# A change to a kernel

A Trainium2 kernel in raw Bass. Each change is traced through the code before it is run; then its result is given, and at the end why.

## The inputs

From the reference program:

~~~python
D_MODEL = 1024
BATCH = 1
SEQ = 256
DEPTH = 2
DEC_BATCH = 8
DEC_SEQ = 8
PAST_LEN = 256
PAGE_SIZE = 128
N_A_LAYERS = DEPTH // 2
N_B_LAYERS = DEPTH - N_A_LAYERS
A_HEADS = 8
A_DV = D_MODEL // A_HEADS
A_DK = A_DV // 2
A_HK = A_HEADS * A_DK
A_HV = A_HEADS * A_DV
A_PROJ = 2 * A_HK + 2 * A_HV + 2 * A_HEADS
MLSTM_CHUNK = 64
B_HEADS = 8
B_HD = D_MODEL // B_HEADS
B_HW = B_HEADS * B_HD
MOBA_BLOCK = 256
MOBA_TOPK = 3
PROMPT_Q_BLOCK = 16
D_FF = 2816
EPS = 1e-6
kernel_name = "yoco_mlstm_moba_macaron_step"
F32 = jnp.float32
_drawn_inputs = setup_inputs
def setup_inputs(seed: int = 0) -> dict:
    key = jax.random.key(seed)
    ks = jax.random.split(key, 24)
    n_pages = PAST_LEN // PAGE_SIZE
    n_pool = (DEC_BATCH * n_pages * 5) // 4
    nrm = jax.random.normal
    x_prompt = nrm(ks[0], (BATCH, SEQ, D_MODEL), F32)
    x_sample = nrm(ks[1], (DEC_BATCH, DEC_SEQ, D_MODEL), F32)
    state_c = 0.1 * nrm(ks[2], (N_A_LAYERS, DEC_BATCH, A_HEADS, A_DK, A_DV), F32)
    state_n = 0.1 * nrm(ks[3], (N_A_LAYERS, DEC_BATCH, A_HEADS, A_DK), F32)
    state_m = 0.5 * nrm(ks[4], (N_A_LAYERS, DEC_BATCH, A_HEADS), F32)
    cache_k = nrm(ks[5], (n_pool, PAGE_SIZE, B_HEADS, B_HD), F32)
    cache_v = nrm(ks[6], (n_pool, PAGE_SIZE, B_HEADS, B_HD), F32)
    page_table = jax.random.permutation(ks[7], n_pool)[:DEC_BATCH * n_pages].reshape(DEC_BATCH, n_pages).astype(jnp.int32)
    g_norm = 1.0 + 0.02 * nrm(ks[8], (DEPTH, 3, D_MODEL), F32)
    w_ffn_in = nrm(ks[9], (DEPTH, 2, D_MODEL, 2 * D_FF), F32) * D_MODEL ** -0.5
    w_ffn_out = nrm(ks[10], (DEPTH, 2, D_FF, D_MODEL), F32) * D_FF ** -0.5
    w_in_a = nrm(ks[11], (N_A_LAYERS, D_MODEL, A_PROJ), F32) * D_MODEL ** -0.5
    b_gate_a = jnp.concatenate([0.1 * nrm(ks[12], (N_A_LAYERS, A_HEADS), F32),
                                3.0 + 0.1 * nrm(ks[13], (N_A_LAYERS, A_HEADS), F32)], axis=-1)
    g_head_a = 1.0 + 0.02 * nrm(ks[14], (N_A_LAYERS, A_HV), F32)
    w_out_a = nrm(ks[15], (N_A_LAYERS, A_HV, D_MODEL), F32) * A_HV ** -0.5
    g_kv = 1.0 + 0.02 * nrm(ks[16], (D_MODEL,), F32)
    w_kv = nrm(ks[17], (D_MODEL, 2 * B_HW), F32) * D_MODEL ** -0.5
    w_q_b = nrm(ks[18], (N_B_LAYERS, D_MODEL, B_HW), F32) * D_MODEL ** -0.5
    w_out_b = nrm(ks[19], (N_B_LAYERS, B_HW, D_MODEL), F32) * B_HW ** -0.5
    g_final = 1.0 + 0.02 * nrm(ks[20], (D_MODEL,), F32)
    return {"x_prompt": x_prompt, "x_sample": x_sample, "state_c": state_c, "state_n": state_n,
            "state_m": state_m, "cache_k": cache_k, "cache_v": cache_v, "page_table": page_table,
            "g_norm": g_norm, "w_ffn_in": w_ffn_in, "w_ffn_out": w_ffn_out, "w_in_a": w_in_a,
            "b_gate_a": b_gate_a, "g_head_a": g_head_a, "w_out_a": w_out_a, "g_kv": g_kv,
            "w_kv": w_kv, "w_q_b": w_q_b, "w_out_b": w_out_b, "g_final": g_final}
def setup_inputs(seed=0):
    import zlib
    import numpy as np
    out = dict(_drawn_inputs(seed))
    spreads = {}
    factors = {'g_head_a': 5.491, 'g_kv': 8.074, 'g_final': 8.649}
    for name, (base, spread) in spreads.items():
        noise = np.random.default_rng([zlib.crc32(name.encode()), seed]).standard_normal(out[name].shape)
        drawn = base * np.exp(spread * noise) if base else spread * noise
        out[name] = __import__('jax').numpy.asarray(drawn.astype(out[name].dtype))
    for name, factor in factors.items():
        out[name] = (out[name] * factor).astype(out[name].dtype)
    return out
~~~

## The kernel

This version passes the check below. Parts that the changes do not touch are left out, as marked.

~~~python
from contextlib import ExitStack
import concourse.bass as bass
from concourse import mybir
D = 1024
KT = D // 128
TP, NB, TS = 256, 8, 8
NS = NB * TS
T = TP + NS
FF = 2816
FK = FF // 128
HALF = FK // 2
H = 8
# ... lines 13 to 18 left out
PAIR = 2 * KT * 128
# ... lines 20 to 34 left out
        self.eng, self.sem, self.n = eng, sem, 0
# ... lines 36 to 39 left out
def trunk_program(nc, w_in, w_out, w_a, w_oa, w_kv, w_q, w_ob, w_gate, x_in, par_in, con_in, row_in,
                  c0_in, kc_in, vc_in, pt_in,
                  y_out, k_out, v_out, cp_out, cs_out, m_out):
# ... lines 43 to 46 left out
    with ctx:
        def sb(name, shape, dt=f32, where=ctx):
            return where.enter_context(nc.sbuf_tensor(name, shape, dt))
        def sem(name):
            return ctx.enter_context(nc.semaphore(name))
        raw = sb("raw", [128, RAW, PAIR])
        w_hi = sb("w_hi", [128, 2, PAIR], f32r)
# ... lines 54 to 63 left out
        root, sqsum = norm_room[:, 0:T], norm_room[:, T:2 * T]
# ... lines 65 to 86 left out
        with ExitStack() as ov:
# ... lines 88 to 118 left out
            with ExitStack() as own:
                f_hi = sb("f_hi", [128, FK, T], f32r, own)
# ... lines 121 to 135 left out
        bank = [ctx.enter_context(nc.psum_tensor(f"bank{i}", [128, 512], f32)) for i in range(8)]
# ... lines 137 to 161 left out
        IN_RING = [c for c in range(CACHE) if c not in ROOM]
        room_loaded = [sem(f"cache_room_loaded{i}") for i in range(EARLY)]
        pair_free = sem("pair_banks_evacuated")
        gate_ready = sem("gate_scaled")
        silu_ready = sem("silu_done")
        hid_ready = sem("hidden_done")
        hid_hi = sem("hidden_hi_done")
        hid_lo = sem("hidden_lo_done")
        x_ready = sem("x_chunk_ready")
        hh_done = sem("h_hi_done")
        hl_done = sem("h_lo_done")
        sq_done = sem("squares_done")
        sum_done = sem("square_sum_done")
        ssq_done = sem("square_total_done")
        root_done = sem("root_done")
        rms_done = sem("rms_done")
        ones_set = sem("ones_set")
        ffn_first = sem("second_ffn_unit_first_half_lo_done")
        FFN_BEGUN = 3
        tot_hi = sem("square_sum_hi_done")
        tot_lo = sem("square_sum_lo_done")
        s_dve = sem("vector_steps")
        s_act = sem("scalar_steps")
        s_out = sem("outputs_stored")
        s_y = sem("y_stored")
# ... lines 187 to 192 stand in the diff
        cp_out_s = sem("prompt_state_stored")
        gates_mm = sem("gates_multiplied")
        wg_zero = sem("gate_weight_pads_zeroed")
        wg_hi_done = sem("gate_weight_hi_done")
        wg_lo_done = sem("gate_weight_lo_done")
        g_low = sem("low_gate_products_copied")
        abs_done = sem("gate_abs_done")
        ln_done = sem("gate_log_done")
        dm_done = sem("m0_minus_m_done")
        mt_done = sem("m_rows_done")
        aw_done = sem("key_weight_rows_done")
        rows_a = sem("rows_by_vector_done")
        rows_b = sem("rows_by_scalar_done")
        rows_t = sem("rows_transposed")
        cols_done = sem("columns_done")
        ac_done = sem("carry_factors_done")
        acb_mm = sem("carry_factors_spread")
        o_even = sem("output_gate_even_chunk_multiplied")
        o_kept = sem("output_gate_chunk_kept")
        tanh_done = sem("output_gate_tanh_done")
        half_gain = sem("head_gains_halved")
        hs_done = sem("sample_parts_gathered")
        rcol_root = sem("token_roots_done")
        rcol_done = sem("token_factors_done")
        v_mm = sem("value_tile_multiplied")
# ... lines 218 to 266 left out
        sm_hi = sem("sample_outputs_hi")
        sm_lo = sem("sample_outputs_lo")
        FFN_UNITS = FK + 2 * KT
        U_FFN = [0, 0, 0, 0]
        at = 0
        U_FFN[0] = at; at += FFN_UNITS
        U_A = at; at += QKV_UNITS + O_UNITS
        U_OA = at; at += 4
        U_FFN[1] = at; at += FFN_UNITS
        U_KV = at; at += 8
        U_FFN[2] = at; at += FFN_UNITS
        U_Q = at; at += 4
        U_OB = at; at += 4
        U_FFN[3] = at; at += FFN_UNITS
        U_END = at
        RING_CACHE = len(IN_RING)
        ORDER = (0, 2, 1, 3)
        V_BANKS = [[bank[i][:, :] for i in b] for b in ((4, 5, 6), (0, 1, 4), (4, 5, 6), (2, 3, 7))]
        V_LAST = (U_A + 3, U_A + 5, U_KV + 5, U_KV + 7)
        P_A = FK
        P_OA = P_A + 4
        P_KV = P_OA + FK
        P_Q = P_KV + 4 + FK
        P_OB = P_Q + 4
        P_FFN = [0, P_OA, P_KV + 4, P_OB]
# ... lines 292 to 298 stand in the diff
            return raw[:, 0, 512 * q:512 * q + 512].rearrange("p (c k x) -> p c k x", c=2, k=2)
        sq_room = k_all
        def gate_part(q, at):
            return wg_hl[:, 128 * q + at:128 * q + at + 64].rearrange("p (f k x) -> p k f x", f=2, k=4)
        def gate_weights(q):
            return wg[:, 4 * q:4 * q + 4, :].rearrange("p k (f x) -> p k f x", x=8)[:, :, 0:5:4, :]
        block = ctx.enter_context(nc.Block())
        def out_bank(h):
            return bank[7] if h < H - 1 else bank[3]
        def cached_at(r):
            i = r - U_OB - 1
            return IN_RING[i] if 0 <= i < RING_CACHE else None
        def unit_at(r):
            return r if r <= U_OB else r - RING_CACHE
        def loads_after(r):
            return sum(16 if cached_at(q) is None else 16 * NPG for q in range(r % RAW, r + 1, RAW))
        def raw_of(n):
            return n if n <= U_OB else n + RING_CACHE
        def raw_of_cache(c):
            return U_OB + 1 + IN_RING.index(c)
        def room_loads(c):
            return 16 * NPG * (1 if c < NB else 2)
        def width(n):
            return OUTU if any(f + FK <= n < f + FFN_UNITS for f in U_FFN) else PAIR
        @block.sync
        def _(sp):
            def slot_free(r):
                before = r - RAW
                if before >= 0 and cached_at(before) is None:
                    sp.wait_ge(lo_done, unit_at(before) + 1)
                elif before >= 0:
                    sp.wait_ge(kv_used, cached_at(before) + 1)
            def load(r, src, w):
                slot_free(r)
                sp.dma_start(raw[:, r % RAW, 0:w], src).then_inc(loaded[r % RAW], 16)
            def ffn(f):
                base = raw_of(U_FFN[f])
                for k in range(RAW):
                    if f == 0 and k == 0:
                        for q in range(4):
                            sp.dma_start(raw[:, 0, 512 * q:512 * q + 512], w_in[0, 0][:, 512 * q:512 * q + 512]
                                         ).then_inc(w0_piece[q] if q < 3 else loaded[0], 16)
                            if q == 0:
                                sp.dma_start(par[:, :], par_in).then_inc(s_par, 16)
                            sp.dma_start(x[:, 2 * q:2 * q + 2, :], x_in[:, 2 * q:2 * q + 2, :]).then_inc(s_x[q], 16)
                        continue
                    if f == 0 and k == 1:
                        half = PAIR // 2
                        sp.dma_start(raw[:, 1, 0:half], w_in[0, 1][:, 0:half]).then_inc(w1_half, 16)
                        sp.dma_start(raw[:, 1, half:PAIR], w_in[0, 1][:, half:PAIR]).then_inc(loaded[1], 16)
                        continue
                    load(base + k, w_in[f, k], PAIR)
                    if f == 0 and k == 2:
                        sp.dma_start(con[:, :], con_in).then_inc(s_con, 16)
                        sp.dma_start(row[:, :], row_in).then_inc(s_con, 16)
                        sp.dma_start(wg[:, :, :], w_gate).then_inc(s_con, 16)
                        sp.dma_start(pages[:, :], pt_in).then_inc(s_pg, 16)
                with sp.Fori(0, (FK - RAW) // RAW) as i:
                    for j in range(RAW):
                        sp.wait_ge(lo_done, i * RAW + (U_FFN[f] + j + 1))
                        sp.dma_start(raw[:, (base + j) % RAW, 0:PAIR],
# ... lines 360 to 377 left out
            sp.wait_ge(s_pg, 16)
            def page_of(c, j):
                at = NPG * (c % NB) + j
                page = sp.value_load(pages[0:1, at:at + 1], min_val=0, max_val=kc_in.shape[0] - 1)
                return (kc_in if c < NB else vc_in)[bass.ds(page, 1), :, :].rearrange("a p c -> p (a c)")
            def load_cache(c):
                r = raw_of_cache(c)
                slot_free(r)
                for j in range(NPG):
                    sp.dma_start(raw[:, r % RAW, j * 1024:j * 1024 + 1024], page_of(c, j)
                                 ).then_inc(loaded[r % RAW], 16)
            sp.wait_ge(unit_done, U_Q)
            def load_room(c, j):
                sp.dma_start(rooms[ROOM[c]][j], page_of(c, j)).then_inc(room_loaded[ROOM[c]], 16)
            load_room(4, 0)
            load_room(4, 1)
            load_room(5, 0)
            load_room(5, 1)
            load_room(6, 0)
            load_cache(0)
            sp.wait_ge(rms_done, 5)
            load_room(6, 1)
            for c in range(1, CACHE):
                if c not in ROOM:
                    load_cache(c)
                elif c >= NB:
                    sp.wait_ge(kv_used, c - NB + 2)
                    for j in range(NPG):
                        load_room(c, j)
            for k in range(1, 4):
                load(raw_of(U_OB + k), w_ob[k], PAIR)
            ffn(3)
# ... lines 410 to 416 stand in the diff
        @block.tensor
        def _(pe):
            def passes(out, wh, wl, mh, ml, first, last):
                pe.matmul(out, wh, mh, start=first, stop=False)
                pe.matmul(out, wh, ml, start=False, stop=False)
                return pe.matmul(out, wl, mh, start=False, stop=last)
            def chunk(out, s, c, first=0):
                for kt in range(first, KT):
                    mm = chunk_part(out, s, c, kt)
                return mm
            def chunk_part(out, s, c, kt):
                w = (c * KT + kt) * 128
                return passes(out, w_hi[:, s, w:w + 128], w_lo[:, s, w:w + 128],
                              h_hi[:, kt, :], h_lo[:, kt, :], kt == 0, kt == KT - 1)
            def split_at_kt(count):
                return lambda kt: pe.wait_ge(hl_done, count + kt + 1)
            def pair_unit(n, p, n_at, p_at, h_wait=None, between=None, added=None, last_of_h=False, begun=0):
                pe.wait_ge(lo_done, n + 1)
                if added:
                    pe.wait_ge(x_ready, added)
                elif p_at >= 2:
                    pe.wait_ge(pair_free, p - 1)
                b = 2 * (p_at % 2)
                if h_wait is None and not last_of_h:
                    chunk(bank[b][:, 0:T], n_at % 2, 0, begun)
# ... lines 442 to 496 left out
            def ffn(f, h_wait, between, behind=None, values=0):
# ... lines 498 to 517 left out
                def out_chunk(m, m_at, wait_hidden):
# ... lines 519 to 521 left out
                    for part in range(2):
                        pe.wait_ge(lo_done, m * 2 + (u + FK + part + 1))
                        s = (u + FK + part) % 2
                        for kt in range(HALF):
# ... lines 526 to 528 left out
                            mm = passes(out, w_hi[:, s, kt * 128:kt * 128 + 128],
                                        w_lo[:, s, kt * 128:kt * 128 + 128],
                                        f_hi[:, g, :], f_lo[:, g, :], g == 0, g == FK - 1)
# ... lines 532 to 540 left out
            def value_tile(s, kt, t, out):
                w = (kt % 4) * 512
                wh, wl = w_hi[:, s, w:w + 512], w_lo[:, s, w:w + 512]
# ... lines 544 to 873 left out
            for h in range(H - 1):
                if h == 1:
                    pe.wait_ge(qa_sp, 4)
                cache_unit(2 * h + 2)
                if h in (2, 4):
                    turn_probs(h - 1)
                if h == 0:
                    cache_unit(3)
                prompt_turn(h)
                if h + 2 < H:
                    prompt_scores(h + 2)
                if h > 0:
                    cache_unit(2 * h + 3)
                if h == H - 2:
                    prompt_turn(H - 1)
                prompt_outputs(h)
                if h in (1, 3):
                    turn_probs(h - 1)
                if h == 5:
                    turn_early_outputs()
            turn_late_outputs(0)
            turn_late_outputs(1)
            prompt_outputs(H - 1)
            def attended_at_kt(kt):
                pe.wait_ge(pr_lo, kt + 1)
# ... lines 899 to 904 stand in the diff
                mm = pe.matmul(bank[6][:, 320 + t:321 + t], norm_room[:, T + 128 * t:T + 128 * t + 128], ones[:, 0:1],
                               start=(t == 0), stop=False, skip_group_check=True)
            mm.then_inc(tok_first, 1)
            pe.wait_ge(sq_done, KT * 6)
            for t in range(3):
# ... lines 910 to 915 stand in the diff
                mm = pe.matmul(bank[7][:, 128 * t:128 * t + n], rcol[0:n, t:t + 1].to_broadcast([n, 128]),
                               ident[0:n, 0:n], start=True, stop=True)
            mm.then_inc(y_factor, 1)
        @block.scalar
        def _(sc):
            chain = Chain(sc, s_act)
            def split(n, n_at, r_val):
                for part in range(2):
                    split_half(n, n_at, r_val, part)
            def split_half(n, n_at, r_val, part):
                w = width(n_at) // 2
                if part == 0:
                    sc.wait_ge(loaded[raw_of(n_at) % RAW], r_val)
                    if n_at >= 2:
                        sc.wait_ge(unit_done, n - 1)
                sc.activation(w_hi[:, n_at % 2, part * w:part * w + w],
                              raw[:, raw_of(n_at) % RAW, part * w:part * w + w], ACT.Copy).then_inc(hi_done, 1)
            def split_at(n):
                if n < U_END:
                    split(n, n, loads_after(raw_of(n)))
            def update(j, m, norm, xr):
                sc.wait_ge(*xr)
                if norm is not None:
                    h_split(m, norm)
                square(j, m)
# ... lines 941 to 949 left out
            def h_split(m, norm):
                sc.activation(h_hi[:, m, :], x[:, m, :], ACT.Copy,
                              scale=par[:, P_G + KT * norm + m:P_G + KT * norm + m + 1]).then_inc(hh_done, 1)
            def root_of(j):
                if j >= 1:
                    sc.wait_ge(sum_done, KT * j)
                    sc.activation(sq_hi, sqsum, ACT.Copy).then_inc(tot_hi, 1)
                sc.wait_ge(ssq_done, j + 1)
                if j >= 1:
                    sc.wait_ge(rms_done, j)
                sc.activation(root[:, :], bank[6][:, 0:T], ACT.Sqrt, bias=epsc[:, 0:1], scale=1.0 / D
                              ).then_inc(root_done, 1)
            def hidden(f, k, k_at):
                c = k + FK * f
                sc.wait_ge(gate_ready, c + 1)
                sc.activation(act[:, k_at % 2, :], gate[:, k_at % 2, :], ACT.Silu).then_inc(silu_ready, 1)
                sc.wait_ge(hid_ready, c + 1)
                dst = f_hi[:, k, :] if isinstance(k, int) else \
                    f_hi[:, bass.ds(k, 1), :].rearrange("p a t -> p (a t)")
                sc.activation(dst, up[:, k_at % 2, :], ACT.Copy).then_inc(hid_hi, 1)
            def ffn(f, j_out, norm, post, xbase):
                u = U_FFN[f]
                post()
                with sc.Fori(1 if f == 0 else 0, (FK - 2) // 4) as i:
                    for j in range(1, 5):
                        n = u + j + 1
                        split(i * 4 + n, n, i * 16 + loads_after(raw_of(n)))
                        hidden(f, i * 4 + (j - 1), j - 1)
                split_at(u + FK)
                hidden(f, FK - 2, FK - 2)
                split_at(u + FK + 1)
                hidden(f, FK - 1, FK - 1)
                split_at(u + FK + 2)
                for m in range(1, KT):
                    split_at(u + FK + 2 * m + 1)
                    update(j_out, m - 1, norm, (x_ready, xbase + m))
                    if f == 3 and m <= 6:
                        sc.activation(x[:, m - 1, :], x[:, m - 1, :], ACT.Copy,
                                      scale=par[:, P_G + KT * N_FIN + m - 1:P_G + KT * N_FIN + m]).then_inc(y_gained, 1)
                    split_at(u + FK + 2 * m + 2)
            sc.wait_ge(s_set, 1)
            sc.activation(root[:, 0:1], epsc[:, :], ACT.Sqrt)
            sc.wait_ge(s_par, 16)
            for q in range(4):
                if q < 3:
                    sc.wait_ge(w0_piece[q], 16)
                else:
                    sc.wait_ge(loaded[0], 16)
                sc.activation(piece(w_hi[:, 0, :], q), raw_piece(q), ACT.Copy
                              ).then_inc(hi_done if q % 2 else hi_piece, 1)
                sc.wait_ge(s_x[q], 16)
                h_split(2 * q, N_A0)
                h_split(2 * q + 1, N_A0)
            sc.wait_ge(s_set, 4)
            def first_post():
                half = PAIR // 2
                sc.wait_ge(w1_half, 16)
                sc.activation(w_hi[:, 1, 0:half], raw[:, 1, 0:half], ACT.Copy).then_inc(hi_done, 1)
                sc.wait_ge(loaded[1], 16)
                sc.activation(w_hi[:, 1, half:PAIR], raw[:, 1, half:PAIR], ACT.Copy).then_inc(hi_done, 1)
                for i in range(2):
                    sc.activation(sq_room[:, 4 * i:4 * i + 4, :], x[:, 4 * i:4 * i + 4, :], ACT.Square
                                  ).then_inc(sq_first, 1)
                split_at(2)
                split_at(3)
# ... lines 1015 to 1023 left out
                for q in range(2):
                    sc.activation(gate_part(q, 0), gate_weights(q), ACT.Copy).then_inc(wg_hi_done, 1)
                sc.wait_ge(sel_set, 1)
                for i in range(2):
                    sc.activation(sel[32 * i:32 * i + 8, :, :],
                                  ident[0:8, 0:8].unsqueeze(2).to_broadcast([8, H, 128]), ACT.Copy).then_inc(sel_done, 1)
            ffn(0, 1, N_A1, first_post, 0)
            def gather_samples(count):
                sc.wait_ge(hl_done, count)
                for i, part in enumerate((h_hi, h_lo)):
                    sc.activation(hs[:, :, 64 * i:64 * i + 64], part[:, :, TP:T].bitcast(f32), ACT.Copy
                                  ).then_inc(hs_done, 1)
            def keep_prompt_values(i):
                sc.wait_ge(rcol_done, i // 2 + 1)
                for t in range(2):
                    sc.wait_ge(v_mm, 2 * i + t + 1)
                    sc.activation(v_tok[:, t, 4 * (i % 2):4 * (i % 2) + 4, 0:DV],
                                  V_BANKS[i][t].rearrange("p (h d) -> p h d", h=4), ACT.Copy,
                                  scale=rcol[:, t:t + 1]).then_inc(v_kept, 1)
            def lower_sample_values(i):
# ... lines 1044 to 1046 left out
                sc.activation(v_part, V_BANKS[i][2][64:128, :], ACT.Copy, scale=rcol[64:128, 2:3]).then_inc(v_half, 1)
# ... lines 1048 to 1054 left out
            sc.activation(g40[:, :], bank[7][64:104, 0:T], ACT.Copy).then_inc(g_low, 1)
# ... lines 1056 to 1070 left out
            sc.activation(neg_hl[0:8, :], neg[:, :], ACT.Copy).then_inc(neg_hi, 1)
# ... lines 1072 to 1079 left out
            sc.activation(cols[:, 0:2, :], bank[6][:, 0:256].rearrange("p (t r) -> p t r", t=2), ACT.Copy
                          ).then_inc(cols_done, 1)
            sc.activation(cols[0:NS, 2, 0:96], bank[6][0:NS, 256:352], ACT.Copy)
            sc.activation(cols[:, 2, 96:104], bank[6][:, 384:392], ACT.Copy).then_inc(cols_done, 1)
            sc.wait_ge(acb_mm, 1)
            sc.activation(acb[:, :, :], bank[7][:, 0:32].rearrange("p (a h) -> p a h", a=4), ACT.Copy
# ... lines 1086 to 1093 left out
            def head_squares(h):
# ... lines 1095 to 1097 left out
                sc.activation(den[:, :].unsqueeze(2),
# ... lines 1099 to 1103 left out
            def prompt_state(h):
# ... lines 1105 to 1107 left out
                sc.activation(cpn[:, :], bank[2][:, 0:DV + 1], ACT.Copy).then_inc(cp_done, 1)
            def head_scale(h):
# ... lines 1110 to 1112 left out
                for t in range(3):
                    sc.activation(ot[:, t, :], bank[6][:, t * (DV + 1):t * (DV + 1) + DV], ACT.Copy,
                                  scale=scl[:, t:t + 1]).then_inc(ot_done, 1)
            def z_split(h):
                sc.wait_ge(z_done, h + 1)
                sc.wait_ge(half_gain, 1)
                sc.activation(h_hi[:, h, :], og[:, h, :], ACT.Copy, scale=par[:, P_HEAD + h:P_HEAD + h + 1]
# ... lines 1120 to 1201 left out
            def prompt_copy(h):
# ... lines 1203 to 1205 left out
                sc.activation(pt[:, h % 2, :], bank[6][:, 0:384], ACT.Copy).then_inc(pr_tc, 1)
            def prompt_hi(h):
                sc.wait_ge(pr_o, h + 1)
                sc.activation(h_hi[:, h, 0:TP], out_bank(h)[:, 0:TP], ACT.Copy).then_inc(pr_hi, 1)
# ... lines 1210 to 1214 left out
            def sample_rows(r, out):
                sc.activation(o_rows[:, r, :], out, ACT.Copy, scale=sst[:, 2, r:r + 1]
                              ).then_inc(sm_oc, 1)
            def early_hi():
                sc.wait_ge(sm_ot, 1)
                sc.activation(h_hi[:, :, TP:TP + SLOT], bank[4][:, 0:256].rearrange("p (h x) -> p h x", h=H),
                              ACT.Copy).then_inc(sm_hi, 1)
            def late_hi(g):
                sc.wait_ge(sm_ot, g + 2)
                sc.activation(h_hi[:, 4 * g:4 * g + 4, TP + SLOT:T],
                              bank[5 - g][:, 0:128].rearrange("p (h x) -> p h x", h=QB),
                              ACT.Copy).then_inc(sm_hi, 1)
# ... lines 1227 to 1244 left out
            sc.wait_ge(sm_og, 1)
            sc.wait_ge(sm_r, 3)
            sample_rows(1, bank[0][:, 0:DV])
            prompt_copy(H - 1)
            late_hi(0)
            late_hi(1)
            prompt_hi(H - 2)
            prompt_hi(H - 1)
            split_at(U_OB + 1)
            for k in range(3):
                split_at(U_OB + 2 + k)
                for c in range(2):
                    update(5, 2 * k + c, None, (x_ready, 4 * KT + 2 * k + c + 1))
            def after_ob():
                resplit(N_B2, U_OB + 3, 5 * KT, 2)
                square(5, 6)
                square(5, 7)
                split_at(U_FFN[3] + 1)
                root_of(5)
            ffn(3, 6, None, after_ob, 5 * KT)
            sc.activation(rcol[:, 0:1], epsc[:, :], ACT.Sqrt)
            sc.wait_ge(x_ready, 6 * KT)
            sc.wait_ge(sum_done, KT * 5 + 7)
            sc.wait_ge(tok_first, 1)
            sc.activation(sq[:, 0, :], x[:, KT - 1, :], ACT.Square).then_inc(sq_done, 1)
# ... lines 1270 to 1275 stand in the diff
            def split(n, n_at):
                split_half(n, n_at, 0)
                split_half(n, n_at, 1)
            def split_half(n, n_at, part, first_done=None):
                w = width(n_at) // 2
                c = slice(part * w, part * w + w)
                ve.wait_ge(hi_done, n * 2 + (part + 1))
                ins = ve.tensor_tensor(w_lo[:, n_at % 2, c], raw[:, raw_of(n_at) % RAW, c],
                                       w_hi[:, n_at % 2, c].bitcast(f32), ALU.subtract)
                if part:
                    ins.then_inc(lo_done, 1)
                elif first_done is not None:
                    ins.then_inc(first_done, 1)
            def split_at(n):
                if n < U_END:
                    split(n, n)
            def h_lo_of(m, norm, count):
                ve.wait_ge(hh_done, count)
                ve.scalar_tensor_tensor(out=h_lo[:, m, :], in0=x[:, m, :],
                                        scalar=par[:, P_G + KT * norm + m:P_G + KT * norm + m + 1],
                                        in1=h_hi[:, m, :].bitcast(f32), op0=ALU.mult, op1=ALU.subtract
                                        ).then_inc(hl_done, 1)
            def sum_lo(j):
                ve.wait_ge(tot_hi, j)
                ve.tensor_tensor(sq_lo, sqsum, sq_hi.bitcast(f32), ALU.subtract).then_inc(tot_lo, 1)
            def rms_of(j):
                ve.wait_ge(root_done, j + 1)
                ve.reciprocal(rms[:, :], root[:, :]).then_inc(rms_done, 1)
                ve.wait_ge(rms_done, j + 1)
            def token_factors():
                parts = "p (t c) -> p t c"
                chain.link(ve.tensor_tensor(diag[:, 0:256].rearrange(parts, t=2), rms[:, 0:256].rearrange(parts, t=2),
                                            ident.unsqueeze(1).to_broadcast([128, 2, 128]), ALU.mult))
                chain.link(ve.tensor_tensor(diag[:, 256:384].rearrange(parts, t=2),
                                            rms[:, TP:T].unsqueeze(1).to_broadcast([128, 2, 64]),
                                            ident.rearrange(parts, t=2), ALU.mult))
                ve.tensor_reduce(rcol[:, :], diag.rearrange(parts, t=3), AX.X, ALU.add).then_inc(rcol_done, 1)
            def scaled(f, k, k_at, p):
                b = 4 if f == 0 and isinstance(k, int) and k == 2 else 2 * ((P_FFN[f] + k_at) % 2)
                ve.wait_ge(unit_done, k + (U_FFN[f] + 1))
                ve.tensor_tensor(gate[:, k_at % 2, :], bank[b][:, 0:T], rms[:, :], ALU.mult).then_inc(gate_ready, 1)
                ve.tensor_tensor(up[:, k_at % 2, :], bank[b + 1][:, 0:T], rms[:, :], ALU.mult).then_inc(pair_free, 1)
            def hidden(f, k, k_at):
# ... lines 1319 to 1321 left out
                ve.tensor_tensor(up[:, k_at % 2, :], up[:, k_at % 2, :], act[:, k_at % 2, :], ALU.mult
                                 ).then_inc(hid_ready, 1)
                ve.wait_ge(hid_hi, c + 1)
                if isinstance(k, int):
                    hi, lo = f_hi[:, k, :], f_lo[:, k, :]
                else:
                    hi, lo = (t[:, bass.ds(k, 1), :].rearrange("p a t -> p (a t)") for t in (f_hi, f_lo))
                ve.tensor_tensor(lo, up[:, k_at % 2, :], hi.bitcast(f32), ALU.subtract).then_inc(hid_lo, 1)
            def add_out(f, m):
                ve.wait_ge(unit_done, U_FFN[f] + FK + 2 * m + 2)
                ve.scalar_tensor_tensor(out=x[:, m, :], in0=bank[4 + m % 2][:, 0:T], scalar=0.5,
                                        in1=x[:, m, :], op0=ALU.mult, op1=ALU.add).then_inc(x_ready, 1)
# ... lines 1334 to 1361 left out
            for q in range(4):
# ... lines 1363 to 1366 left out
                ve.tensor_tensor(piece(w_lo[:, 0, :], q), raw_piece(q), piece(w_hi[:, 0, :], q).bitcast(f32),
# ... lines 1368 to 1371 left out
            def first_post():
                half = PAIR // 2
                for k in (1, 2):
                    ve.wait_ge(hi_done, 2 * k + 1)
                    ve.tensor_tensor(w_lo[:, k % 2, 0:half], raw[:, k, 0:half], w_hi[:, k % 2, 0:half].bitcast(f32),
# ... lines 1377 to 1392 left out
                ve.tensor_scalar(par[:, P_HEAD:P_HEAD + H], par[:, P_HEAD:P_HEAD + H], 0.5, None, ALU.mult
# ... lines 1394 to 1400 left out
            def project(k):
                b = 2 * ((P_A + k) % 2)
                ve.wait_ge(unit_done, U_A + k + 1)
                for c in range(2):
                    src = bank[b + c][:, 0:T]
                    if k < 2:
                        ins = ve.scalar_tensor_tensor(out=kT[:, 2 * k + c, 0:T], in0=src,
                                                      scalar=DK ** -0.5, in1=rms[:, :],
                                                      op0=ALU.mult, op1=ALU.mult)
                    else:
                        ins = ve.tensor_tensor(qT[:, 2 * (k - 6) + c, :], src, rms[:, :], ALU.mult)
                ins.then_inc(pair_free, 1)
            def keep_sample_values(i):
# ... lines 1414 to 1416 left out
                ve.scalar_tensor_tensor(out=v_tok[0:NS, 2, 4 * (i % 2):4 * (i % 2) + 4, 0:DV],
                                        in0=V_BANKS[i][2][0:NS, :].rearrange("p (h d) -> p h d", h=4),
                                        scalar=rcol[0:NS, 2:3], in1=v_part.rearrange("p (h d) -> p h d", h=4),
                                        op0=ALU.mult, op1=ALU.add).then_inc(v_sum, 1)
            def keep_gate(c):
# ... lines 1422 to 1425 left out
                ve.tensor_tensor(og[:, c, :], bank[0][:, 0:T], rms[:, :], ALU.mult).then_inc(o_kept, 1)
# ... lines 1427 to 1434 left out
            chain.link(ve.tensor_tensor(g40[:, :], g40[:, :], rms[0:40, :], ALU.mult))
# ... lines 1436 to 1439 left out
            ve.scalar_tensor_tensor(out=fa[:, :], in0=fz[:, :], scalar=-1.0, in1=fz[:, :],
                                    op0=ALU.mult, op1=ALU.max).then_inc(abs_done, 1)
# ... lines 1442 to 1447 left out
            chain.link(ve.tensor_tensor_scan(cb[:, :], row[:, R_MUL:R_MUL + T], fz[:, :], 0.0,
                                             ALU.mult, ALU.add))
# ... lines 1450 to 1454 left out
            ve.tensor_scalar(neg[:, 0:T], cm[:, :], -1.0, None, ALU.mult)
# ... lines 1456 to 1460 left out
            ve.tensor_tensor(g40[0:8, TP:T].rearrange(seqs, b=NB), tmp[:, TP:T].rearrange(seqs, b=NB),
                             cm[:, TP:T].rearrange(seqs, b=NB)[:, :, TS - 1:TS].to_broadcast([8, NB, TS]),
# ... lines 1463 to 1467 left out
            ve.tensor_copy(mo[:, 1:1 + NB].unsqueeze(2), mt[:, TP:T].rearrange(seqs, b=NB)[:, :, TS - 1:TS]
# ... lines 1469 to 1472 left out
            for half in range(2):
                last = neg[:, T:384].rearrange("k (a s t) -> k a s t", a=4, s=2)[:, :, half, TS - 1:TS]
                ve.tensor_tensor(ac_rhs[:, half, :, :], last.to_broadcast([8, 4, H]),
                                 row[:, R_DEL:R_DEL + 8].unsqueeze(1).to_broadcast([8, 4, H]), ALU.mult
# ... lines 1477 to 1482 left out
            def weigh_keys(t):
                w = 128 if t < 2 else NS
                ve.wait_ge(kt_tr, t + 1)
                ve.tensor_tensor(kw[0:w, t, :].rearrange("p (h d) -> p h d", h=H),
                                 bank[6 + t % 2][0:w, :].rearrange("p (h d) -> p h d", h=H),
                                 cols[0:w, t, 32:40].unsqueeze(2).to_broadcast([w, H, DK]), ALU.mult
                                 ).then_inc(kw_done, 1)
            ve.wait_ge(cols_done, 2)
            chain.link(ve.scalar_tensor_tensor(out=least[:, :, :], in0=cols[:, :, 96:96 + H], scalar=EPS,
                                               in1=cols[:, :, 96:96 + H], op0=ALU.mult, op1=ALU.mult))
# ... lines 1493 to 1505 left out
            def spread_queries(h):
                hp, r = h // 2, slice(64 * (h % 2), 64 * (h % 2) + 64)
                for half in range(2):
                    ve.tensor_tensor(
# ... lines 1510 to 1512 left out
                        ALU.mult).then_inc(qm_done, 1)
            def spread_keys(h):
                if h >= 2:
                    ve.wait_ge(head_st, h - 1)
                ve.tensor_tensor(kwm[:, h % 2, :, :],
                                 kw[0:NS, 2, h * DK:h * DK + DK].unsqueeze(1).to_broadcast([NS, 4, DK]),
                                 con[0:NS, C_B4:C_B4 + 4].unsqueeze(2).to_broadcast([NS, 4, DK]), ALU.mult
                                 ).then_inc(kwm_done, 1)
            def weights(h):
                ve.wait_ge(head_s, h // 2 + 1)
                ve.wait_ge(w_done, 3 * h + 3)
                ve.tensor_tensor(pmat[:, 0:448], score_bank[h % 2][:, 0:448], dmat[:, :], ALU.mult).then_inc(p_done, 1)
            def variances(h):
                ve.wait_ge(ssq_h, 4 * h + 4)
                chain.link(ve.scalar_tensor_tensor(out=den[:, :].unsqueeze(2), in0=den[:, :].unsqueeze(2), scalar=EPS,
                                                   in1=least[:, :, h:h + 1], op0=ALU.mult, op1=ALU.max))
                ve.scalar_tensor_tensor(out=var[:, :], in0=ssqh[:, :], scalar=1.0 / DV, in1=den[:, :],
                                        op0=ALU.mult, op1=ALU.add).then_inc(s_in, 1)
            def states(h):
# ... lines 1532 to 1535 left out
                for a in range(4):
                    ins = ve.scalar_tensor_tensor(
                        out=cn[:, a, :], in0=c0[:, h % 2, a, :], scalar=acb[:, a, h:h + 1],
                        in1=state_part[a], op0=ALU.mult, op1=ALU.add)
                ins.then_inc(cn_done, 1)
            def gated(h):
                ve.wait_ge(ot_tr, h + 1)
                ve.wait_ge(tanh_done, h + 1)
                ve.scalar_tensor_tensor(out=og[:, h, :], in0=og[:, h, :], scalar=1.0, in1=bank[3][:, 0:T],
                                        op0=ALU.add, op1=ALU.mult).then_inc(z_done, 1)
            def z_split(h):
                ve.wait_ge(hh_done, 2 * KT + h + 1)
                ve.wait_ge(half_gain, 1)
                ve.scalar_tensor_tensor(out=h_lo[:, h, :], in0=og[:, h, :], scalar=par[:, P_HEAD + h:P_HEAD + h + 1],
                                        in1=h_hi[:, h, :].bitcast(f32), op0=ALU.mult, op1=ALU.subtract
# ... lines 1551 to 1609 left out
            def kv_post(k):
                b = 2 * ((P_KV + k) % 2)
                ve.wait_ge(unit_done, U_KV + k + 1)
                for c in range(2):
                    ins = ve.tensor_tensor(k_all[:, 2 * k + c, :], bank[b + c][:, 0:T], rms[:, :], ALU.mult)
# ... lines 1615 to 1635 left out
            def q_post(k):
                b = 2 * ((P_Q + k) % 2)
                ve.wait_ge(unit_done, U_Q + k + 1)
                for c in range(2):
                    ins = ve.scalar_tensor_tensor(out=qa[:, 2 * k + c, :], in0=bank[b + c][:, 0:T],
                                                  scalar=128 ** -0.5, in1=rms[:, :],
                                                  op0=ALU.mult, op1=ALU.mult)
# ... lines 1643 to 1666 left out
            def prompt_bias(h):
# ... lines 1668 to 1670 left out
                ve.scalar_tensor_tensor(out=pp[:, h % 2, :], in0=con[:, C_ND:C_ND + 384], scalar=SLOPE[h],
                                        in1=bank[5][:, 0:384], op0=ALU.mult, op1=ALU.add).then_inc(pr_b, 1)
# ... lines 1673 to 1676 left out
            def prompt_probs(h):
                ve.wait_ge(pr_e, 2 * h + 2)
                chain.link(ve.reciprocal(st[:, h % 2, 4:6], st[:, h % 2, 2:4]))
                for i, c in enumerate((slice(0, 128), slice(128, 384))):
                    ins = ve.tensor_scalar(pp[:, h % 2, c], pp[:, h % 2, c], st[:, h % 2, 4 + i:5 + i], None,
                                           ALU.mult)
# ... lines 1683 to 1687 left out
            def sample_bias(i):
                r = ORDER[i]
                ve.wait_ge(kv_used, 4 * (i // 2) + 4)
                chain.link(ve.scalar_tensor_tensor(
                    out=ss[:, r, :], in0=con[:, C_NDS:C_NDS + PAST + SLOT], scalar=con[:, C_SL + r // 2:C_SL + r // 2 + 1],
                    in1=bank[r][:, 0:PAST + SLOT], op0=ALU.mult, op1=ALU.add))
# ... lines 1694 to 1704 left out
            def last_rows():
                ve.wait_ge(kv_used, 2 * NB)
                ve.wait_ge(sm_r, 4)
                ve.tensor_scalar(o_rows[:, 3, :], bank[2][:, 0:DV], sst[:, 2, 3:4], None, ALU.mult
# ... lines 1709 to 1730 left out
                if h == 6:
                    early_lo()
                if h + 2 < H:
                    prompt_bias(h + 2)
            last_rows()
            late_lo(0)
            late_lo(1)
            prompt_lo(H - 2)
            prompt_lo(H - 1)
            split_at(U_OB + 1)
            for k in range(3):
                add_pair(U_OB, P_OB, k)
                split_at(U_OB + 2 + k)
            def after_ob():
                for m in range(KT):
                    if m == KT - 2:
                        add_pair(U_OB, P_OB, 3)
                    h_lo_of(m, N_B2, 7 * KT + m + 1)
                split_half(U_FFN[3] + 1, U_FFN[3] + 1, 0, ffn_first)
                sum_lo(5)
                split_half(U_FFN[3] + 1, U_FFN[3] + 1, 1)
                rms_of(5)
            ffn(3, None, 0, after_ob)
            add_out(3, KT - 1)
            ve.wait_ge(rcol_root, 1)
            ve.reciprocal(rcol[:, :], rcol[:, :]).then_inc(rcol_done, 1)
            ve.wait_ge(y_factor, 1)
            for m, e in Y_PARTS:
                if e - m == 2:
                    ve.wait_ge(y_gained, e)
                    ve.tensor_tensor(x[:, m:e, :], x[:, m:e, :], bank[7][:, 0:T].unsqueeze(1).to_broadcast([128, 2, T]),
                                     ALU.mult).then_inc(y_done, 1)
                else:
                    ve.scalar_tensor_tensor(out=x[:, m, :], in0=x[:, m, :],
                                            scalar=par[:, P_G + KT * N_FIN + m:P_G + KT * N_FIN + m + 1],
                                            in1=bank[7][:, 0:T], op0=ALU.mult, op1=ALU.mult).then_inc(y_done, 1)
        @block.gpsimd
        def _(gp):
            def add_squares(j, count=KT):
                for m in range(count):
                    c = KT * (j - 1) + m
                    gp.wait_ge(sq_done, c + 1)
                    if m == 0:
                        gp.wait_ge(ssq_done, j)
                        gp.tensor_copy(sqsum[:, :], sq[:, m % 2, :]).then_inc(sum_done, 1)
                    else:
                        gp.wait_ge(sum_done, c)
                        gp.tensor_tensor(sqsum[:, :], sqsum[:, :], sq[:, m % 2, :], ALU.add).then_inc(sum_done, 1)
            gp.memset(epsc[:, :], EPS).then_inc(s_set, 1)
            gp.memset(ones_r[:, :].bitcast(f32), 1.0).then_inc(ones_set, 1)
            gp.memset(wg_hl[:, :].bitcast(f32), 0.0).then_inc(wg_zero, 1)
            gp.memset(sel[:, :, :].bitcast(f32), 0.0).then_inc(sel_set, 1)
            gp.memset(mhalf[:, :], -0.5).then_inc(s_set, 1)
            gp.memset(v_tok[:, :, :, DV:DV + 1], 1.0).then_inc(s_set, 1)
            gp.memset(v_tok[:, 2, :, 0:DV], 0.0).then_inc(s_set, 1)
            gp.wait_ge(s_set, 4)
            add_squares(1)
            gp.wait_ge(unit_done, U_A)
            gp.memset(neg_hl[:, :].bitcast(f32), 0.0)
            gp.memset(rows[:, T:T + 2 * TS], 1.0)
            gp.memset(rows[:, 0:T], 0.0).then_inc(zero_done, 1)
            gp.memset(kT[:, :, T:384], 0.0).then_inc(zero_done, 1)
            gp.memset(cols[:, 2, :], 1.0).then_inc(zero_done, 1)
            gp.memset(pmat[:, 448:512], 0.0)
            gp.memset(qm[:, :, :, :], 0.0).then_inc(zero_done, 1)
            for h in range(2):
                gp.dma_start(c0[:, h, :, :], c0_in[h]).then_inc(c0_load[h], 16)
            gp.wait_ge(mo_done, 2)
            gp.dma_start(m_out, mo[:, :]).then_inc(s_out, 16)
            for h in range(H):
                gp.wait_ge(s_in, h + 1)
                gp.tensor_tensor(scl[:, :], var[:, :], mhalf[:, :], ALU.pow).then_inc(s_pow, 1)
                gp.wait_ge(cn_done, h + 1)
                if h + 2 < H:
                    gp.dma_start(c0[:, h % 2, :, :], c0_in[h + 2]).then_inc(c0_load[h % 2], 16)
                gp.dma_start(cs_out[h], cn[:, :, :]).then_inc(cn_out, 16)
                if h % 2 == 0:
                    gp.wait_ge(cp_done, h // 2 + 1)
                    gp.dma_start(cp_out[h:h + 2].rearrange("h d v -> (h d) v"), cpn[:, :]).then_inc(cp_out_s, 16)
            add_squares(2)
            add_squares(3)
            gp.wait_ge(v_kept, 8)
            gp.wait_ge(v_sum, 4)
            gp.dma_start(k_out, k_all[:, :, :]).then_inc(s_out, 16)
            gp.dma_start(v_out, v_tok[:, :, :, 0:DV]).then_inc(s_out, 16)
            add_squares(4)
            gp.wait_ge(unit_done, U_Q)
            gp.memset(q_spread[:, :, :, :], 0.0).then_inc(spread_set, 1)
            gp.memset(p_spread[:, :, :, :, :], 0.0).then_inc(spread_set, 1)
# ... lines 1820 to 1825 stand in the diff
    p = np.arange(128)[:, None]
    con[:, C_ID:C_ID + 128] = np.eye(128)
    s, t = p, np.arange(256)[None, :]
    con[:, C_CAP:C_CAP + 256] = np.where(s <= t, 0.0, -BIG)
    con[:, C_CAP + 256:C_CAP + 384] = np.where(s <= t[:, :128], 0.0, -BIG)
    ts = np.arange(NS)[None, :]
    con[:, C_CAP + 384:C_CAP + 448] = np.where((p < NS) & (p // TS == ts // TS) & (p <= ts), 0.0, -BIG)
    masked = -1e30
    con[:, C_ND:C_ND + 128] = np.where(t[:, :128] <= p, t[:, :128] - p, masked)
    con[:, C_ND + 128:C_ND + 384] = np.where(t <= 128 + p, t - 128 - p, masked)
    con[:, C_NDS:C_NDS + 256] = t - (PAST + p % TS)
    tn, pn = t[:, :SLOT], p % SLOT
    con[:, C_NDS + 256:C_NDS + 256 + SLOT] = np.where((pn // TS == tn // TS) & (tn <= pn), tn - pn, masked)
    con[:, C_SL:C_SL + 2] = np.array(slopes()).reshape(2, QB).T[np.arange(128) // SLOT]
    con[:, C_BM:C_BM + 8] = p // TS == np.arange(8)[None, :]
    con[:, C_B4:C_B4 + 4] = p % 32 // TS == np.arange(4)[None, :]
    row = np.zeros((8, R_COLS), np.float32)
    row[:, R_HALF:R_HALF + 64] = 1.0
    row[:, R_HALF + 192:R_HALF + 256] = 1.0
    starts = np.zeros(T, bool)
    starts[0] = True
    starts[TP::TS] = True
    row[:, R_MUL:R_MUL + T] = np.where(starts, 0.0, 1.0)
    row[:, R_NEG:R_NEG + T] = np.where(starts, -BIG, 0.0)
    row[:, R_DEL:R_DEL + 8] = np.eye(8)
# ... lines 1851 to 1866 left out
def kernel(**inputs):
# ... lines 1868 to 1918 left out
    outs = {"y_out": (128, KT, T), "k_out": (128, H, T), "v_out": (128, 3, H, DV), "cp_out": (H, DK, DV + 1),
# ... lines 1920 to 1926 left out
    y = r["y_out"].transpose(2, 1, 0).reshape(T, D)
# ... lines 1928 to 1937 left out
~~~

## The check

Each version is built for the chip and then run in the instruction-level simulator with its race detector on. The run must end, and the outputs must be finite and agree with the reference within bounds. A version can fail by a data race, a semaphore race, a deadlock, NaN or inf, wrong values, a read of memory that it has not written, or a refusal by the build. The simulator fills memory that was never written with NaN and refuses most reads of bytes that still belong to an earlier tile.

## Change 1, to the kernel above

~~~diff
--- before.py
+++ after.py
@@ -187,6 +187,8 @@
         y_done = sem("y_part_done")
         y_gained = sem("y_chunk_times_gain")
         y_factor = sem("y_factor_spread")
+        factor_kept = sem("y_factor_copied")
+        y_pool = sem("y_part_of_gpsimd_done")
         tok_first = sem("first_seven_token_totals")
         mo_done = sem("last_m_gathered")
         spread_set = sem("spread_zeros_set")
@@ -292,7 +294,7 @@
         HALVES = {1: ((10, 0),), 2: ((10, 1),), 3: ((11, 0),), 4: ((11, 1),), 5: ((12, 0),), 6: ((12, 1),),
                   7: ((13, 0), (13, 1))}
         XB = [0, 2 * KT, 3 * KT, 5 * KT]
-        Y_PARTS = ((0, 2), (2, 4), (4, 6), (6, 7), (7, 8))
+        Y_PARTS = ((0, 2), (2, 4), (6, 7), (7, 8))
         def piece(t, q):
             return t.rearrange("p (c k x) -> p c k x", c=2, k=KT)[:, :, 2 * q:2 * q + 2, :]
         def raw_piece(q):
@@ -410,7 +412,7 @@
             for i, (m, e) in enumerate(Y_PARTS):
                 sp.wait_ge(y_done, i + 1)
                 sp.dma_start(y_out[:, m:e, :], x[:, m:e, :]).then_inc(s_y, 16)
-            sp.wait_ge(s_y, 16 * len(Y_PARTS))
+            sp.wait_ge(s_y, 16 * len(Y_PARTS) + 16)
             sp.wait_ge(cn_out, 16 * H)
             sp.wait_ge(cp_out_s, 16 * H // 2)
             sp.wait_ge(s_out, 16 * 3)
@@ -899,6 +901,10 @@
                 pe.wait_ge(sm_lo, kt // 4 + 2)
             units_to_x(U_OB, P_OB, 4 * KT, 0, 4, attended_at_kt)
             ffn(3, split_at_kt(7 * KT), None, lambda: total(5))
+            def keep_clock(count):
+                for k in range(count):
+                    pe.matmul(bank[0][:, 0:T], w_hi[:, 0, k * 128:k * 128 + 128], f_hi[:, k, :], start=True, stop=True)
+            keep_clock(5)
             pe.wait_ge(sum_done, KT * 5 + 7)
             pe.wait_ge(root_done, 6)
             for t in range(3):
@@ -910,6 +916,7 @@
                 mm = pe.matmul(bank[6][:, 320 + t:321 + t], norm_room[:, 2 * T + 128 * t:2 * T + 128 * t + 128],
                                ones[:, 0:1], start=False, stop=True, skip_group_check=True)
             mm.then_inc(ssq_done, 1)
+            keep_clock(4)
             pe.wait_ge(rcol_done, 3)
             for t in range(3):
                 n = min(128, T - 128 * t)
@@ -1270,6 +1277,11 @@
             sc.wait_ge(ssq_done, 7)
             sc.activation(rcol[:, :], bank[6][:, 320:323], ACT.Sqrt, bias=epsc[:, 0:1], scale=1.0 / D
                           ).then_inc(rcol_root, 1)
+            sc.wait_ge(rms_done, 6)
+            sc.wait_ge(y_factor, 1)
+            sc.activation(root[:, :], bank[7][:, 0:T], ACT.Copy).then_inc(factor_kept, 1)
+            sc.wait_ge(y_pool, 1)
+            sc.dma_start(y_out[:, 4:6, :], x[:, 4:6, :]).then_inc(s_y, 16)
         @block.vector
         def _(ve):
             chain = Chain(ve, s_dve)
@@ -1820,6 +1832,10 @@
             gp.memset(p_new[:, :, :], 0.0).then_inc(spread_set, 1)
             add_squares(5)
             add_squares(6, KT - 1)
+            gp.wait_ge(y_gained, 6)
+            gp.wait_ge(factor_kept, 1)
+            gp.tensor_tensor(x[:, 4:6, :], x[:, 4:6, :], root.unsqueeze(1).to_broadcast([128, 2, T]), ALU.mult
+                             ).then_inc(y_pool, 1)
 def _constants():
     import numpy as np
     con = np.zeros((128, C_COLS), np.float32)
~~~

### Trace

1. The hunks, in order.
 - Two semaphores are added, `factor_kept` and `y_pool`.
 - `Y_PARTS` loses `(4, 6)` and keeps four parts.
 - SP's last `s_y` wait becomes 16*4+16 = 80.
 - PE gets `keep_clock(5)` after `ffn(3)` and `keep_clock(4)` after `ssq_done`. It writes `bank[0][:, 0:320]` and reads `w_hi[:, 0, ...]` and `f_hi[:, k, :]`.
 - ScalarE gets waits on `rms_done` 6 and `y_factor` 1, a copy of `bank[7][:, 0:T]` into `root`, a wait on `y_pool`, and a DMA of `x[:, 4:6, :]`.
 - GpSimd gets waits on `y_gained` 6 and `factor_kept` 1, then a multiply of `x[:, 4:6, :]` by `root`.

2. Semaphores. Each new one has a single incrementer. `factor_kept` goes 0 to 1 on ScalarE's copy, and `y_pool` goes 0 to 1 on GpSimd's multiply. Each is waited for at 1. The total number of semaphores cannot be formed from the printed lines, and growth is two.

3. `Y_PARTS` on VectorE and SP. VectorE runs (0,2), (2,4), (6,7), (7,8) and increments `y_done` to 1, 2, 3, 4. SP's loop has i = 0..3 and waits for 1..4, storing the same chunks. Does any chunk go missing? Chunks 0,1, 2,3, 6 and 7 go through SP and 4,5 through ScalarE, so all eight are stored. VectorE's waits on `y_gained` are 2 and 4, both reachable, since ScalarE increments for m = 1..6.

4. `s_y`. Four SP DMAs give 64 and ScalarE's gives 16, total 80. Could a partial count meet the wait? Only the full 80 equals the sum of all five, and it is the sole wait, so sharing the semaphore between two queues does no harm.

5. `keep_clock` operands. For count 5, k = 0..4, the weight columns are 0..639 of slot 0. An FFN output unit covers `HALF` = 11 weight blocks of 128 columns, 1408 in all, so these bytes lie inside the last even unit. The moving operand is 128 x 320, the output 320 fp32, under one bank. Both operands are f32r, as in `passes`.
 Is slot 0 written and quiet? PE waits `lo_done` for every output unit; `lo_done` follows VectorE's wait on `hi_done`, which follows ScalarE's write. `split_at` does nothing at `n < U_END` false, so no later write touches the slot. `f_hi` is written by `hidden` on ScalarE. The exact wait in `out_chunk` is left out, but the output matmuls read all 22 chunks of `f_hi` and `f_lo`, the latter produced after `hid_hi`.

6. `keep_clock` against readers of bank 0. The last readers in FFN 3 are VectorE's `scaled` multiplies. `hid_lo` follows them on VectorE's queue through `hid_ready` and `hid_hi`, and PE needs all of the hidden values before its output chunks finish. `add_out` reads banks 4 and 5. The tail reads banks 6 and 7. Nothing reads bank 0 after FFN 3, so the junk results reach nobody. `start=True` clears only bank 0's bits; the group in bank 6 columns 320..322 keeps its own.
 The second call, k = 0..3, sits between `ssq_done` and the wait on `rcol_done` 3. It waits for nothing, so no cycle comes from it.

7. Write to `root`. `root` is `norm_room[:, 0:T]`, columns 0..319. The last reader shown is `ve.reciprocal(rms[:, :], root[:, :])` in `rms_of(5)`, which brings `rms_done` to 6. ScalarE waits for 6 first. PE's tail reads `norm_room` from column T upward: 320..703, then 640..1023. Neither range touches 0..319. This place is safe.

8. GpSimd's multiply. All operands are in SBUF, which GpSimd may use; the PSUM factor has been copied to `root`, so the ban on PSUM is respected. The broadcast of [128, T] to [128, 2, T] matches `x[:, 4:6, :]`.
 Who writes chunks 4 and 5 before? ScalarE's in-place gain for m = 5 and 6 brings `y_gained` to 5 and 6, and GpSimd waits 6. The squares read those chunks earlier on ScalarE's queue, ahead of the gain, and `x_ready` precedes both. `add_squares(6, KT - 1)` finishes without needing anything new. ScalarE's DMA follows `y_pool`.

9. Is there a wait cycle? ScalarE needs `y_factor` from PE, PE needs `rcol_done` 3 from VectorE, VectorE needs `rcol_root`, and ScalarE has already issued that before the new waits. GpSimd needs ScalarE's `factor_kept`; ScalarE then waits for GpSimd. The chain has no loop.

10. The readers of bank 7. PE fills `bank[7][:, 128*t : 128*t + n]`, and the last matmul does `mm.then_inc(y_factor, 1)`. Two engines now wait on that value:
 - VectorE: `ve.wait_ge(y_factor, 1)`, then `ve.tensor_tensor(x[:, m:e, :], ..., bank[7][:, 0:T]...)` for (0,2).
 - ScalarE: `sc.wait_ge(y_factor, 1)`, then `sc.activation(root[:, :], bank[7][:, 0:T], ACT.Copy)`.
 Does anything order the two? VectorE's extra wait is on `y_gained` 2, met long before. ScalarE's extra wait, `rms_done` 6, is met long before too. VectorE never waits for `factor_kept`; only GpSimd does. ScalarE never waits for `y_done`. So both are released by the same increment and both read all 128 partitions of bank 7, all four quadrants. VectorE makes four such reads in a row, the first over 640 elements, so ScalarE's 320-element read falls within them.

11. Is read beside read harmless? By value it would be, but the Trainium skill's PSUM page says otherwise: ScalarE reading with VectorE reading one bank and quadrant at once raises `PSUM_COLLISION`, and colliding readers mostly get wrong data. It asks for guarding by bank and quadrant, reads included. Before the change VectorE was the only reader of bank 7 here. In the same kernel, shared banks are handed over: ScalarE's read of `bank[7][64:104]` carries `g_low`, and `prompt_hi` carries `pr_hi`. The new copy has no such handover toward VectorE.

12. Weighing. Semaphore counts, the filler matmuls, the reuse of `root`, the GpSimd operands and the stores all close. What stands is the unordered ScalarE and VectorE read of bank 7, released together on every schedule. The forecast is a PSUM bank conflict at the tail, reported as a race. The remaining doubt is whether the detector counts two reads of one bank; if it does not, the values are right and the version passes.

Verdict before the run: it fails with a data race (chance of passing: 30 in 100).

### Result

The version failed with a data race.

~~~text
PsumBankConflict: PSUM bank conflict (core 0): DVE READ(bank7) and the earlier Activation READ(bank7) both use PSUM bank 7, partitions 0-31, and nothing orders them: the earlier instruction is Activation instruction #846 and engine DVE is only synchronized with Activation instructions through #845.
Prior Instruction I-7403 : ACT Activation wait:S[y_factor_spread]>=1 out=[dt.float32@norm_room_set:[[1280, 128], [1, 320]]] in=[dt.float32@bank7_set:[[512, 128], [1, 320]], 0, 1, 0] func=ActivationFunctionType.Copy  update:S[y_factor_copied]++1
Current Instruction I-9265 : DVE TensorTensor wait:S[y_chunk_times_gain]>=2 out=[dt.float32@x_set:[[2560, 128], [1, 640]]] in=[dt.float32@x_set:[[2560, 128], [1, 640]], dt.float32@bank7_set:[[512, 128], [0, 2], [1, 320]]] op=AluOpType.mult  update:S[y_part_done]++1
~~~

## Trying a fix

Step 10 found it: I-7403 is ScalarE's copy of bank 7 (`y_factor_copied`), I-9265 VectorE's 640-element (0,2) multiply. VectorE is synchronized only through Activation #845, the copy being #846. A VectorE wait on `factor_kept` before its loop orders all four reads.

~~~diff
--- before.py
+++ after.py
@@ -1768,4 +1768,5 @@
             ve.reciprocal(rcol[:, :], rcol[:, :]).then_inc(rcol_done, 1)
             ve.wait_ge(y_factor, 1)
+            ve.wait_ge(factor_kept, 1)
             for m, e in Y_PARTS:
                 if e - m == 2:
~~~

The copy completes before `factor_kept` reaches 1, so every VectorE read of bank 7 follows it. The copy needs only `rms_done` 6 and `y_factor` 1, both produced before the new wait, so no cycle arises. No semaphore or space is added, and the count stays 1 for both waiters. A second fault in the fillers or the GpSimd multiply could still show, but their operands and orderings close in the trace. Chance of passing: 90 in 100.

The patched version passed the check.

The run confirms that the named pair was the fault: waiting on `factor_kept` cures it by placing ScalarE's copy before all four VectorE reads. The patched version was not run on a chip. The whole change stays; given up is any overlap of the copy with VectorE's multiplies. ScalarE could instead wait for `y_done` 4 before copying, which would hold back GpSimd.

## Why change 1 failed

The rule comes from the message and from the Trainium skill's PSUM page: two engines may not access one bank and quadrant together, reads against reads included. Before the change, VectorE's only bank partner at these lines was PE, and `y_factor` ordered the two.

A chip would be harmed too if the reads overlap: the page reports `PSUM_COLLISION`, status 1004 and mostly wrong data. An overlap in this kernel on a chip was not run.

The trace in hindsight. The forecast was right. Steps 10 and 11 decided it, and both hold: one found the missing order, the other supplied the rule for two reads.

Step 10's "falls within them" is a timing guess; the message shows missing order, not an overlap. Step 5 rested on the left-out lines of `out_chunk`, and step 2 could not total the semaphores. The result settles step 12's doubt: the detector does count two reads of one bank. The patched version keeps both `keep_clock` calls and GpSimd's multiply, and it passed with them.

To carry over. When a change gives a second engine an access to a PSUM bank and quadrant that another engine also uses, look for a chain of waits that puts one access after the other has completed, directly or through a third engine. Being ordered after the same writer is not enough, even where both only read.
